# A change to a kernel

A Trainium2 kernel in raw Bass. Each change is traced through the code before it is run; then its result is given, and at the end why.

## The inputs

From the reference program:

~~~python
D_MODEL = 1024
BATCH = 1
SEQ = 256
DEPTH = 2
CHUNK = 64
PE_DIM = 256
EPS = 1e-6
M_HEADS = 4
M_DK = 256
M_DV = 256
M_QK = M_HEADS * M_DK
M_V = M_HEADS * M_DV
CONV_K = 4
R_HEADS = 4
R_DK = 256
R_DV = 512
R_QK = R_HEADS * R_DK
R_V = R_HEADS * R_DV
ROPE_BASE = 10000.0
D_FF = 4 * D_MODEL
IN_SIZES = (M_QK, M_QK, M_V, M_V, M_HEADS, M_HEADS, R_QK, R_QK, R_V, R_V, D_MODEL, D_MODEL)
N_IN = M_QK * 2 + M_V * 2 + M_HEADS * 2 + R_QK * 2 + R_V * 2 + D_MODEL * 2
F_GATE_OFFSET = M_QK * 2 + M_V * 2 + M_HEADS
GLA_HEADS = 4
GLA_VW = D_MODEL // 2
GLA_DV = GLA_VW // GLA_HEADS
GLA_KW = GLA_VW // 2
GLA_DK = GLA_KW // GLA_HEADS
GLA_LORA = 16
GLA_TAU = 16.0
GLA_CHUNK = 64
RWKV_W = D_MODEL - GLA_VW
RWKV_HEAD = 64
RWKV_HEADS = RWKV_W // RWKV_HEAD
RWKV_W_LORA = 32
RWKV_A_LORA = 32
RWKV_G_LORA = 96
RWKV_LNX_EPS = 64e-5
ATT_HEADS = 8
ATT_HEAD = D_MODEL // ATT_HEADS
IDX_HEADS = 8
IDX_DIM = 64
TOPK_MAX = 256
Q_BLOCK = 128
ROPE_THETA = 10000.0
NEG = -1e30
def setup_inputs(seed=0):
    out = dict(first_inputs(seed))
    for name, value in second_inputs(seed + 1).items():
        if name != "x":
            out[name + "_2"] = value
    return out
def setup_inputs(seed=0):
    import zlib
    import numpy as np
    out = dict(_drawn_inputs(seed))
    spreads = {}
    factors = {'conv_b': 5.812,
     'norm3_g': 3.933,
     'gla_a_b_2': 4.439,
     'gla_norm_g_2': 4.668,
     'rwkv_w2_2': 8.0,
     'rwkv_a0_2': 3.334,
     'rwkv_lnx_g_2': 2.856,
     'rwkv_lnx_b_2': 5.013}
    for name, (base, spread) in spreads.items():
        noise = np.random.default_rng([zlib.crc32(name.encode()), seed]).standard_normal(out[name].shape)
        drawn = base * np.exp(spread * noise) if base else spread * noise
        out[name] = __import__('jax').numpy.asarray(drawn.astype(out[name].dtype))
    for name, factor in factors.items():
        out[name] = (out[name] * factor).astype(out[name].dtype)
    return out
~~~

## The kernel

This version passes the check below. Parts that the changes do not touch are left out, as marked.

~~~python
from contextlib import ExitStack
import numpy as np
import concourse.bass as bass
from concourse import mybir
F32 = mybir.dt.float32
F32R = mybir.dt.float32r
U32 = mybir.dt.uint32
ALU = mybir.AluOpType
ACT = mybir.ActivationFunctionType
AXX = mybir.AxisListType.X
P = 128
D = 1024
S = 256
TT = S // P
KD = D // P
LAYERS = 2
CW = 512
KB = 4
TW = KB * CW
RAW = 4
SPLIT = 2
# ... lines 22 to 25 left out
NEG = 1e30
# ... lines 27 to 54 left out
COL = {}
_c = 0
for _name, _n in (("norm1", 8), ("norm2", 8), ("norm3", 8), ("bmqk", 16), ("brqk", 16), ("convw", 64), ("convb", 16),
                  ("bff1", 32), ("gatew", 64)):
    COL[_name] = _c
# ... lines 60 to 65 stand in the diff
                  ("one", 1)):
    CONST_A[_name] = (_c, _n)
# ... lines 68 to 85 left out
PEER_Q, PEER_UV = (16, 160), (20, 164)
# ... lines 87 to 95 left out
KEYS, PH, PK = 128, 8, 16
JH = KEYS // 2
PAIRS = JH // 2
GT = 4
HOT = 3
GROUPS = S // GT
EXPERT_PAIRS = 2 * PAIRS
# ... lines 103 to 121 left out
PAIRS_BEFORE = {_h: _p + (_u == UNITS - 1) for _p in GROUPS_IN for _u, _h in GROUPS_IN[_p]}
PAIR_OF = {_h: _p for _p in GROUPS_IN for _, _h in GROUPS_IN[_p]}
TOKENS_BEFORE = [GT * sum(PAIRS_BEFORE[_h] <= _p for _h in range(GROUPS)) for _p in range(EXPERT_PAIRS)]
WEIGHED = [_p for _p in range(EXPERT_PAIRS) if TOKENS_BEFORE[_p]]
# ... lines 126 to 168 left out
HALVES = tuple(slice(t * P, (t + 1) * P) for t in range(TT))
FT = EW // P
GP = GH // 2
CH = P // CHUNK_T
# ... lines 173 to 180 stand in the diff
EVEN_ACT = steps("side", "gates", "lnexp", "w", "a", "decays", "keys", "copied", "std")
# ... lines 182 to 184 left out
RW_PE = steps("bonus", "norm", "nat", "lr", "x0", *LEVEL_STEPS[2:], "z", "y")
# ... lines 186 to 192 left out
class Order:
    def __init__(self, eng, own):
        self.eng, self.own, self.count = eng, own, {}
    def __call__(self, ins, signal=None):
        s = self.own if signal is None else signal
        self.count[s] = self.count.get(s, 0) + 1
        ins.then_inc(s, 1)
        self.eng.wait_ge(s, self.count[s])
    def also(self, ins):
        self.count[self.own] = self.count.get(self.own, 0) + 1
        ins.then_inc(self.own, 1)
# ... lines 204 to 208 left out
class Common:
    def __init__(self, nc, ctx, weights):
        def sb(name, shape, dt=F32):
            return ctx.enter_context(nc.sbuf_tensor(name, shape, dt))
        def sem(name):
            return ctx.enter_context(nc.semaphore(name))
        self.weights = weights
        self.raw = sb("raw", [P, RAW, TW])
        self.w_hi = sb("w_hi", [P, SPLIT, TW], F32R)
        self.w_lo = sb("w_lo", [P, SPLIT, TW], F32R)
        self.x = sb("x", [P, TT, D])
        self.lead = sb("lead", [P, LEAD])
        self.act_hi = sb("act_hi", [P, KD, S], F32R)
        self.act_lo = sb("act_lo", [P, KD, S], F32R)
        self.ident = self.lead[:, 0:P]
        self.small = self.lead[:, P:P + SMALL]
        self.const_lead = self.lead[:, P + SMALL:P + SMALL + CONSTS_B - CONST_LEAD]
        self.psum = [ctx.enter_context(nc.psum_tensor(f"bank{b}", [P, CW], F32)) for b in range(8)]
        self.raw_loaded = [sem(f"raw_loaded{r}") for r in range(RAW)]
        self.hi_ready = sem("hi_ready")
        self.lo_ready = sem("lo_ready")
        self.tile_used = sem("tile_used")
        self.x_ready = sem("x_ready")
        self.out_stored = sem("out_stored")
def first_block(nc, ctx, m, x_in, rows, cols, bgate, p_t, w_pe, final_row, identity, consts_a):
    raw, w_hi, w_lo, x, act_hi, act_lo, ident, psum = m.raw, m.w_hi, m.w_lo, m.x, m.act_hi, m.act_lo, m.ident, m.psum
    raw_loaded, hi_ready, lo_ready, tile_used, x_ready = m.raw_loaded, m.hi_ready, m.lo_ready, m.tile_used, m.x_ready
    def sb(name, shape, dt=F32, stack=ctx):
        return stack.enter_context(nc.sbuf_tensor(name, shape, dt))
    def sem(name):
        return ctx.enter_context(nc.semaphore(name))
# ... lines 240 to 242 left out
        first, n = CONST_A[name]
# ... lines 244 to 251 left out
    mix_hi = sb("mix_hi", [P, 16, S], F32R, memory)
    mix_lo = sb("mix_lo", [P, 16, S], F32R, memory)
# ... lines 254 to 258 left out
    col = sb("col", [P, COLS_A], F32, memory)
# ... lines 260 to 292 left out
    col_loaded = sem("col_loaded")
# ... lines 294 to 299 left out
    std_ready = sem("std_ready")
    front_added = sem("front_added")
    half_done = sem("half_done")
    half_added = sem("half_added")
    xn_ready = sem("xn_ready")
# ... lines 305 to 310 stand in the diff
    lnf_ready = sem("lnf_ready")
# ... lines 312 to 318 left out
    tap_ready = sem("tap_ready")
    conv_done = sem("conv_done")
    mqk_ready = sem("mqk_ready")
    rqk_ready = sem("rqk_ready")
    score_done = sem("score_done")
    weighed_ready = sem("weighed_ready")
    y_done = sem("y_done")
    my_read = sem("my_read")
    ry_read = sem("ry_read")
    stats_ready = sem("stats_ready")
    hstd_ready = sem("hstd_ready")
    gated = sem("gated")
    y_ready = sem("y_ready")
    merged_ready = sem("merged_ready")
    sq_ready = sem("sq_ready")
    ff_hi = sem("ff_hi")
    ff_lo = sem("ff_lo")
# ... lines 336 to 342 left out
    with nc.Block() as block:
        @block.sync
        def _(sp):
# ... lines 346 to 348 left out
            with sp.Fori(1, LAYERS * TILES_A // RAW + 1) as n:
                for r in range(RAW):
                    sp.wait_ge(lo_ready, n * RAW + (r - RAW + 1))
                    sp.dma_start(raw[:, r, :], m.weights[n * RAW + r]).then_inc(raw_loaded[r], 16)
        @block.gpsimd
        def _(pool):
            pool.dma_start(ident, identity).then_inc(ident_loaded, 16)
            for layer in range(LAYERS):
                if layer:
                    pool.wait_ge(t_lo, layer * A_LAYER["t_lo"])
                pool.dma_start(col[:, :], cols[layer]).then_inc(col_loaded, 16)
                pool.dma_start(bgate_row[:, :], bgate[layer].partition_broadcast(P)).then_inc(col_loaded, 16)
                if layer == 0:
                    pool.dma_start(const_a[:, :], consts_a).then_inc(const_loaded, 16)
                for r in range(ROWS_A):
                    if layer and r < RROW:
                        wait_read(pool, ROW_CHUNK[ROWS_A - RROW + r], layer - 1)
                    if r >= RROW:
                        if r - RROW in GAIN_ROWS:
                            pool.wait_ge(y_ready, GAIN_ROWS[r - RROW] + layer * A_LAYER["y_ready"])
                        else:
                            wait_read(pool, ROW_CHUNK[r - RROW], layer)
                    if r == ROW_OF["ffb2", 0]:
                        pool.wait_ge(t_lo, T_MG + layer * A_LAYER["t_lo"])
                        pool.dma_start(wpe_sb, w_pe[layer]).then_inc(pe_loaded, 16)
                        pool.dma_start(pt_sb, p_t[layer]).then_inc(pe_loaded, 16)
                    pool.dma_start(row[:, r % RROW, :], rows[layer, r].partition_broadcast(P)).then_inc(row_loaded[r % RROW], 16)
            for r in range(2):
# ... lines 377 to 382 left out
        def _(pe):
            def mm2(dst, lh, ll, rh, first):
                nc.tensor.matmul(dst, lh, rh, start=first, stop=False)
                nc.tensor.matmul(dst, ll, rh, start=False, stop=False)
# ... lines 387 to 396 left out
            def natural(base, k0, c, per, hi, lo, ready, tiles, half):
                for j in range(per) if tiles is None else tiles:
                    k = k0 + j
# ... lines 400 to 418 stand in the diff
            def featured(base, k0, c, hi, lo, ready):
# ... lines 420 to 438 stand in the diff
                    for k in (2 * b, 2 * b + 1):
# ... lines 440 to 442 left out
                    last.then_inc(trans_done, 1)
            pe.wait_ge(ident_loaded, 16)
            for layer in range(LAYERS):
# ... lines 446 to 449 left out
                def nat(name, i, hi, lo, ready=None, tiles=None, half=None, warmth=0):
                    if tiles is None or 0 in tiles:
                        bank_free(CHUNK[name, i])
                        warm(2 * (CHUNK[name, i] % 2), warmth)
                    natural(base, TILE[name, i], CHUNK[name, i], PER_CHUNK[name], hi, lo, ready, tiles, half)
# ... lines 455 to 465 stand in the diff
                        for k in range(KD):
                            last = nc.tensor.transpose(psum[4 + k // 2][:, (k % 2) * S + t * P:(k % 2) * S + (t + 1) * P],
                                                       gate[:, t, k * P:(k + 1) * P], ident)
# ... lines 469 to 478 stand in the diff
                            ts = slice(t * P, (t + 1) * P)
# ... lines 480 to 486 stand in the diff
                pe.wait_ge(lf_ready, 1 + layer * A_LAYER["lf_ready"])
# ... lines 488 to 508 left out
                def attend(h0, width, values, qk_ready, v_chunk, y_read, between, warmth=0):
                    def outputs(h):
                        pe.wait_ge(weighed_ready, h0 + h + 1 + layer * A_LAYER["weighed_ready"])
# ... lines 512 to 518 left out
                        nc.tensor.matmul(psum[7][:, 0:width], w[:, 2 * P:3 * P], values(1, h), start=False, stop=True).then_inc(y_done, 1)
                    def scores(h):
                        if h >= 2:
                            pe.wait_ge(weighed_ready, h0 + h - 1 + layer * A_LAYER["weighed_ready"])
# ... lines 523 to 528 left out
                        last.then_inc(score_done, 1)
# ... lines 530 to 544 left out
                attend(0, MDV + 1, lambda t, h: val_m[:, t, h, :], mqk_ready, CHUNK["mv", 1], my_read,
                       lambda i, j: nat("mo", i, act_hi, act_lo, tiles=(j,)), warmth=2)
                nat("gm", 0, act_hi, act_lo)
                nat("gm", 1, act_hi, act_lo, tiles=(0,), warmth=3)
# ... lines 549 to 555 stand in the diff
                    feat("rqk", i, act_hi, act_lo)
                for i in range(4):
                    nat("rv", i, act_hi, act_lo)
                attend(HEADS, RDV, lambda t, h: val_r[:, t, h * RDV:(h + 1) * RDV], rqk_ready, CHUNK["rv", 3], ry_read,
                       lambda i, j: nat("rg", i, act_hi, act_lo, tiles=(j,)))
                nat("rg", 2, act_hi, act_lo)
                nat("rg", 3, act_hi, act_lo, warmth=3)
                nat("gr", 0, act_hi, act_lo)
# ... lines 564 to 580 stand in the diff
                for half, (one, two) in enumerate((("ffa1", "ffa2"), ("ffb1", "ffb2"))):
# ... lines 582 to 596 stand in the diff
                        for k in range(2):
                            last = nc.tensor.matmul(psum[4 + 2 * i + t][:, :], pt_sb[:, k, t * P:(t + 1) * P],
                                                    wpe_sb[:, k, i * CW:(i + 1) * CW], start=k == 0, stop=k == 1)
                last.then_inc(pe_mm, 1)
                nat("peg", 1, act_hi, act_lo, half=half_done)
                wait_read(pe, CHUNK["peg", 0], layer)
# ... lines 603 to 607 left out
        def _(act):
            def split_hi(base, k, free=True):
# ... lines 610 to 612 left out
                nc.scalar.activation(w_hi[:, k % SPLIT, :], raw[:, k % RAW, :], ACT.Copy).then_inc(hi_ready, 1)
# ... lines 614 to 635 left out
            for layer in range(LAYERS):
# ... lines 637 to 642 left out
                def norm(i):
# ... lines 644 to 647 left out
                    if i == 0:
                        act.wait_ge(col_loaded, layer * 32 + 32)
                        do(nc.scalar.activation(gw_hi[:, :, :].rearrange("p k n -> p (k n)"), col[:, COL["gatew"]:COL["gatew"] + 64], ACT.Copy), gw_split)
                    g0 = COL[f"norm{i + 1}"]
                    first = (T_H, T_H2, T_H3)[i]
                    for b in range(KD // 2):
                        act.wait_ge(trans_done, first + b + 1 + layer * A_LAYER["trans_done"])
# ... lines 655 to 661 stand in the diff
                        do(nc.scalar.activation(mix_hi[:, k0 + 2 * b:k0 + 2 * b + 2, :].rearrange("p k s -> p (k s)"),
                                                psum[4 + b][:, :], ACT.Copy), t_hi)
# ... lines 664 to 795 left out
                for i in range(2):
# ... lines 797 to 800 left out
                    for t in range(TT):
                        if i and t == 0:
                            act.wait_ge(half_done, 3 + layer * A_LAYER["half_done"])
# ... lines 804 to 812 left out
        def _(dve):
            def split_lo(base, k):
                dve.wait_ge(hi_ready, base + (k + 1))
                nc.vector.tensor_tensor(w_lo[:, k % SPLIT, :], raw[:, k % RAW, :], w_hi[:, k % SPLIT, :].bitcast(F32), ALU.subtract).then_inc(lo_ready, 1)
# ... lines 817 to 819 left out
            for layer in range(LAYERS):
# ... lines 821 to 830 left out
                def norm(i, name=None):
                    if i:
                        dve.wait_ge(half_done, i + layer * A_LAYER["half_done"])
# ... lines 834 to 839 left out
                    for t in range(TT):
                        dve.wait_ge(std_ready, TT * i + t + 1 + layer * A_LAYER["std_ready"])
# ... lines 842 to 845 left out
                    if i == 0:
                        dve.wait_ge(col_loaded, layer * 32 + 32)
                        dve.wait_ge(gw_split, 1 + layer * A_LAYER["gw_split"])
# ... lines 849 to 861 stand in the diff
                        ks = slice(k0 + 2 * b, k0 + 2 * b + 2)
                        do(V.tensor_tensor(mix_lo[:, ks, :].rearrange("p k s -> p (k s)"), psum[4 + b][:, :],
                                           mix_hi[:, ks, :].rearrange("p k s -> p (k s)").bitcast(F32), ALU.subtract), t_lo)
# ... lines 865 to 877 left out
                def convolve(i, a):
                    dve.wait_ge(tap_ready, 2 * i + a + 1 + layer * A_LAYER["tap_ready"])
                    for j in range(1, 4):
                        for f in (2 * a, 2 * a + 1):
                            w = COL["convw"] + 16 * j + 4 * i + f
                            ins = V.scalar_tensor_tensor(out=conv[:, f, :], in0=shifted[:, f, j:j + S], scalar=col[:, w:w + 1],
# ... lines 884 to 915 left out
                for h in range(HEADS):
                    m = psum[4 + h // 2][:, (h % 2) * S:(h % 2 + 1) * S]
                    for b, t, masked in ((0, 0, 1), (1, 1, 0), (2, 1, 1)):
                        dst, src = decayed[:, h, b, :], m[:, t * P:(t + 1) * P]
                        ins = V.tensor_tensor(dst, src, cst("mask"), ALU.add) if masked else V.tensor_copy(dst, src)
# ... lines 921 to 929 left out
                def weigh(h0, h, scale, weights_of):
                    dve.wait_ge(score_done, h0 + h + 1 + layer * A_LAYER["score_done"])
                    if h >= 2:
                        dve.wait_ge(y_done, h0 + h - 1 + layer * A_LAYER["y_done"])
# ... lines 934 to 945 left out
                def m_output(h):
                    dve.wait_ge(y_done, h + 1 + layer * A_LAYER["y_done"])
# ... lines 948 to 989 left out
                gating("mo", 0, 1, merged[:, :, 0:CW])
# ... lines 991 to 997 stand in the diff
                for i in range(2):
                    stream("bm", i)
                    taken("bm", i)
# ... lines 1001 to 1003 left out
                        do(V.tensor_tensor(merged[:, t, cs], psum[2 * (CHUNK["bm", i] % 2) + t][:, :], gate[:, t, cs], ALU.mult), read_dve if t else None)
# ... lines 1005 to 1024 left out
                def r_output(h):
                    dve.wait_ge(ry_read, h + 1 + layer * A_LAYER["ry_read"])
# ... lines 1027 to 1050 left out
                        gating("rg", 2, 4 + 3, pre)
                    gate_in("rg", i, pre)
# ... lines 1053 to 1067 stand in the diff
                        cs = slice(i * CW, (i + 1) * CW)
# ... lines 1069 to 1075 stand in the diff
                def residual(name, i):
# ... lines 1077 to 1085 left out
                for half, (one, two) in enumerate((("ffa1", "ffa2"), ("ffb1", "ffb2"))):
                    for i in range(4):
                        stream(one, i)
                        wait_read(dve, CHUNK[one, i], layer)
                        do(V.tensor_tensor(conv[:, :, :], conv[:, :, :], conv[:, :, :], ALU.mult), sq_ready)
                        dve.wait_ge(ff_hi, 4 * half + i + 1 + layer * A_LAYER["ff_hi"])
# ... lines 1092 to 1121 left out
            for t in range(TT):
                dve.wait_ge(std_ready, TT * 3 * LAYERS + t + 1)
# ... lines 1124 to 1127 left out
def second_block(nc, ctx, m, base, erows, ecols, lora_w, side_w, keys, ln_rows, consts_b, spill, out):
    raw, w_hi, w_lo, x, act_hi, act_lo, ident, psum = m.raw, m.w_hi, m.w_lo, m.x, m.act_hi, m.act_lo, m.ident, m.psum
    raw_loaded, hi_ready, lo_ready, tile_used = m.raw_loaded, m.hi_ready, m.lo_ready, m.tile_used
    V, A = nc.vector, nc.scalar
# ... lines 1132 to 1134 left out
    def sem(name):
        return ctx.enter_context(nc.semaphore(name))
# ... lines 1137 to 1140 left out
        first, n = CONST_B[name]
# ... lines 1142 to 1185 left out
    kk = sb("kk", [P, FT, S], F32, rw)
# ... lines 1187 to 1209 left out
    nat = {"a": nat_of(cw), "b": nat_of(pm), "k": nat_of(pinv), "v": nat_of(sgw)}
# ... lines 1211 to 1275 left out
    before = {}
# ... lines 1277 to 1280 left out
        before[_k] = holder.get(buffer[_k])
# ... lines 1282 to 1296 left out
    tr_hi = sem("b_tr_hi")
    tr_lo = sem("b_tr_lo")
    half_done = sem("b_half_done")
# ... lines 1300 to 1330 left out
    def wait_lo(eng, k):
        by_pool, count = LO_COUNT[k - base] if k >= base else (False, k + 1)
        eng.wait_ge(lo_pool if by_pool else lo_ready, count)
# ... lines 1334 to 1341 left out
        for layer in range(LAYERS):
# ... lines 1343 to 1364 left out
    def _(pool):
# ... lines 1366 to 1375 left out
        def lo(k):
            pool.wait_ge(hi_ready, k + 1)
            nc.gpsimd.tensor_tensor(lo_of(k), raw[:, k % RAW, :], hi_of(k).bitcast(F32), ALU.subtract).then_inc(lo_pool, 1)
# ... lines 1379 to 1384 left out
        def peer_layer(layer):
            first, g0 = base + PEER_UV[layer], GROUPS * layer
            def weigh(g):
                pool.wait_ge(hot_eq, g0 + g + 1)
# ... lines 1389 to 1413 left out
        peer_layer(1)
# ... lines 1415 to 1422 stand in the diff
            for _ in range(n):
# ... lines 1424 to 1426 left out
        def natural(name, i, tiles=(0, 1), split=None, half=None):
# ... lines 1428 to 1430 left out
            for j in tiles:
                k = k0 + j
# ... lines 1433 to 1451 stand in the diff
        def featured(name, i, split=None):
            c, k0 = CHUNK_B[name, i], base + TILE_B[name, i]
            if c >= 2:
                wait_read(pe, c - 2)
# ... lines 1456 to 1477 stand in the diff
                if ready is not None:
                    for _ in range(warmth[t]):
                        mm(psum[4][:, :].rearrange("p (k s) -> p k s", k=2)[:, :, HALVES[t]], ident, wide_ident[:, 0:2, :], start=True, stop=True)
                    pe.wait_ge(x_ready, normed(ready, t))
# ... lines 1482 to 1490 left out
        for g in range(2):
            for k in range(KD):
                dst, ws = psum[4][:, g * S:(g + 1) * S], slice(g * P, (g + 1) * P)
# ... lines 1494 to 1679 left out
        def peer_layer(layer, split):
# ... lines 1681 to 1691 left out
            tile, g0, p0, w0 = base + PEER_UV[layer], GROUPS * layer, EXPERT_PAIRS * layer, len(WEIGHED) * layer
# ... lines 1693 to 1703 left out
            def hidden(p):
# ... lines 1705 to 1713 left out
                def product(of, jj, by, **marks):
                    nonlocal done
                    ws = slice((2 * kk_ + jj) * P, (2 * kk_ + jj + 1) * P)
                    ins = mm(psum[4 + p % 2][:, jj * S:(jj + 1) * S], of[:, ws], by[:, kk_, :], **marks)
# ... lines 1718 to 1730 left out
            def output(o):
# ... lines 1732 to 1736 left out
                for group in [(t,) for t in range(TT)] if end else [tuple(range(TT))]:
                    parts = [(t, jj, c) for t in group for jj in range(2) for c in range(2)]
# ... lines 1739 to 1849 left out
        do = Order(act, act_own)
# ... lines 1851 to 1856 left out
        def stream(name, i, tiles=(0, 1)):
# ... lines 1858 to 2095 left out
        do = Order(dve, dve_own)
# ... lines 2097 to 2102 left out
        def stream(name, i, tiles=(0, 1)):
# ... lines 2104 to 2183 left out
            do(V.tensor_scalar(rkind[:, f, :], cst("half"), ecolumn("r_k", f), None, ALU.mult))
        dve.wait_ge(even_act, EVEN_ACT["decays"])
        do(V.scalar_tensor_tensor(out=qin[:, :, :], in0=gqk[:, 0:2, :], scalar=GDK ** -0.5, in1=eb[:, :, :], op0=ALU.mult, op1=ALU.mult))
# ... lines 2187 to 2474 left out
        def rope(dst, src, width, t, signal=None):
# ... lines 2476 to 2622 left out
    parts = {"cum": t >= p, "ones": np.ones((P, P)), "mask": np.where(t >= p, 0.0, NEG),
             "decay": np.concatenate(decay, 1) / 16.0, "cos": np.cos(ang.astype(np.float64)), "sin": np.sin(ang.astype(np.float64)), "headsel": sel,
             "eps": np.full((P, 1), EPS), "one": np.ones((P, 1))}
# ... lines 2626 to 2640 left out
        ws = {"bm": i["w_bm"][l], "br": i["w_br"][l], "out": i["w_out"][l], "ffa1": ff1[:, :2048], "ffa2": ff2[:2048],
              "ffb1": ff1[:, 2048:], "ffb2": ff2[2048:], "peg": i["w_pe_gate"][l]}
# ... lines 2643 to 2677 left out
    parts = {"same_head": same, "upto": (p <= t) & same, "strict_upto": np.concatenate([q < u, q <= u], 1),
             "diag2": p // GDK == np.arange(2 * P)[None, :] // GDV, "levels": np.concatenate(levels, 1), "eye64": q == u, "level0_t": (q % 2 == 0) & (u == q + 1),
             "keep": np.broadcast_to(np.arange(S) % CHUNK_T != 0, (P, S)), "half": p // RN == np.arange(2)[None, :],
             "iota": np.broadcast_to(np.arange(P), (P, P)), "causal": (np.arange(S) <= tok[:, :, None]).reshape(P, -1),
             "cos128": np.cos(angles(128)), "sin128": np.sin(angles(128)), "cos64": np.cos(angles(64)), "sin64": np.sin(angles(64)),
             "ln_eps": np.full((P, 1), LN_EPS), "lnx_eps": np.full((P, 1), LNX_EPS), "one": np.ones((P, 1))}
# ... lines 2684 to 2687 left out
    tiles = []
    for first in range(0, KEYS // 2, PAIRS):
# ... lines 2690 to 2711 left out
    for layer in range(LAYERS):
# ... lines 2713 to 2731 left out
    arrays, first = _first_block_arrays(i)
# ... lines 2733 to 2742 left out
~~~

## The check

Each version is built for the chip and then run in the instruction-level simulator with its race detector on. The run must end, and the outputs must be finite and agree with the reference within bounds. A version can fail by a data race, a semaphore race, a deadlock, NaN or inf, wrong values, a read of memory that it has not written, or a refusal by the build. The simulator fills memory that was never written with NaN and refuses most reads of bytes that still belong to an earlier tile.

## Change 1, to the kernel above

~~~diff
--- before.py
+++ after.py
@@ -60,6 +60,7 @@
     _c += _n
 COLS_A = _c
 T_H, T_YM, T_YR, T_MG, T_H2, T_H3 = 0, 4, 8, 16, 20, 24
+M_YM, M_YR, M_MG = 0, 4, 12
 CONST_A = {}
 _c = 0
 for _name, _n in (("cum", P), ("ones", P), ("mask", P), ("decay", HEADS * 384), ("cos", S), ("sin", S), ("headsel", HEADS * P),
@@ -173,8 +174,8 @@
 A_LAYER = {"conv_done": 8, "decay_ready": 4, "ff_hi": 8, "ff_lo": 8, "floor_ready": 1, "fm_ready": 1, "gate_mm": 5,
            "gated": 14, "gi_ready": 1, "gw_split": 2, "gz_ready": 1, "half_done": 3, "hstd_ready": 2, "lf_ready": 1,
            "lnf_ready": 1, "m_ready": 1, "merged_ready": 2, "mmask_ready": 4, "pe_mm": 1, "read_act": 16, "read_dve": 28,
-           "rqk_ready": 4, "ry_read": 4, "score_done": 8, "sq_ready": 8, "stats_ready": 2, "std_ready": 6, "t_hi": 28,
-           "t_lo": 28, "tap_ready": 8, "trans_done": 28, "weighed_ready": 8, "xn_ready": 6, "y_done": 8, "y_ready": 6}
+           "rqk_ready": 4, "ry_read": 4, "score_done": 8, "sq_ready": 8, "stats_ready": 2, "std_ready": 6, "n_hi": 24, "n_lo": 24, "t_hi": 16,
+           "t_lo": 16, "tap_ready": 8, "trans_done": 28, "weighed_ready": 8, "xn_ready": 6, "y_done": 8, "y_ready": 6}
 def steps(*names):
     return {name: i + 1 for i, name in enumerate(names)}
 EVEN_PE = steps("side", "la", "w", "a", "g", "scores", "keys", "kv", "o")
@@ -305,6 +306,8 @@
     trans_done = sem("trans_done")
     t_hi = sem("t_hi")
     t_lo = sem("t_lo")
+    n_hi = sem("n_hi")
+    n_lo = sem("n_lo")
     gw_split = sem("gw_split")
     gate_mm = sem("gate_mm")
     gz_ready = sem("gz_ready")
@@ -400,19 +403,37 @@
                     pe.wait_ge(hi_ready, base + (k + 1))
                     apart = half is not None and j == per - 1
                     for group in [(t,) for t in range(TT)] if apart else [tuple(range(TT))]:
-                        for kk in range(KB):
-                            ki, ws = j * KB + kk, slice(kk * CW, (kk + 1) * CW)
-                            if ready is not None and 0 in group:
-                                ready(j, kk)
-                            for t in group:
-                                ts = slice(t * P, (t + 1) * P)
-                                mm2(psum[2 * (c % 2) + t][:, :], hi[:, ki, ts], lo[:, ki, ts], w_hi[:, k % SPLIT, ws], ki == 0)
-                        pe.wait_ge(lo_ready, base + (k + 1))
-                        for kk in range(KB):
-                            ki, ws = j * KB + kk, slice(kk * CW, (kk + 1) * CW)
-                            for t in group:
-                                last = nc.tensor.matmul(psum[2 * (c % 2) + t][:, :], hi[:, ki, t * P:(t + 1) * P], w_lo[:, k % SPLIT, ws],
-                                                        start=False, stop=ki == per * KB - 1)
+                        if ready is not None:
+                            for kk in range(KB):
+                                ki, ws = j * KB + kk, slice(kk * CW, (kk + 1) * CW)
+                                ready.high(ki)
+                                for t in group:
+                                    nc.tensor.matmul(psum[2 * (c % 2) + t][:, :], hi[:, ki, t * P:(t + 1) * P], w_hi[:, k % SPLIT, ws],
+                                                     start=ki == 0, stop=False)
+                            pe.wait_ge(lo_ready, base + (k + 1))
+                            for kk in range(KB):
+                                ki, ws = j * KB + kk, slice(kk * CW, (kk + 1) * CW)
+                                for t in group:
+                                    nc.tensor.matmul(psum[2 * (c % 2) + t][:, :], hi[:, ki, t * P:(t + 1) * P], w_lo[:, k % SPLIT, ws],
+                                                     start=False, stop=False)
+                            for kk in range(KB):
+                                ki, ws = j * KB + kk, slice(kk * CW, (kk + 1) * CW)
+                                ready.low(ki)
+                                for t in group:
+                                    last = nc.tensor.matmul(psum[2 * (c % 2) + t][:, :], lo[:, ki, t * P:(t + 1) * P], w_hi[:, k % SPLIT, ws],
+                                                            start=False, stop=ki == per * KB - 1)
+                        else:
+                            for kk in range(KB):
+                                ki, ws = j * KB + kk, slice(kk * CW, (kk + 1) * CW)
+                                for t in group:
+                                    ts = slice(t * P, (t + 1) * P)
+                                    mm2(psum[2 * (c % 2) + t][:, :], hi[:, ki, ts], lo[:, ki, ts], w_hi[:, k % SPLIT, ws], ki == 0)
+                            pe.wait_ge(lo_ready, base + (k + 1))
+                            for kk in range(KB):
+                                ki, ws = j * KB + kk, slice(kk * CW, (kk + 1) * CW)
+                                for t in group:
+                                    last = nc.tensor.matmul(psum[2 * (c % 2) + t][:, :], hi[:, ki, t * P:(t + 1) * P], w_lo[:, k % SPLIT, ws],
+                                                            start=False, stop=ki == per * KB - 1)
                         if apart and 0 in group:
                             last.then_inc(half, 1)
                     last.then_inc(tile_used, 1)
@@ -420,19 +441,38 @@
                 for j in range(2):
                     k = k0 + j
                     pe.wait_ge(hi_ready, base + (k + 1))
-                    order = [(kk, f) for f in range(4) for kk in range(KB)] if ready is None else [(kk, f) for kk in range(KB) for f in range(4)]
-                    for kk, f in order:
-                        if ready is not None and f == 0:
-                            ready(j, kk)
-                        ki, ws = j * KB + kk, slice(kk * CW + f * P, kk * CW + (f + 1) * P)
-                        dst = psum[2 * (c % 2) + f // 2][:, (f % 2) * S:(f % 2 + 1) * S]
-                        nc.tensor.matmul(dst, w_hi[:, k % SPLIT, ws], hi[:, ki, :], start=ki == 0 and f % 2 == 0, stop=False)
-                        nc.tensor.matmul(dst, w_hi[:, k % SPLIT, ws], lo[:, ki, :], start=False, stop=False)
-                    pe.wait_ge(lo_ready, base + (k + 1))
-                    for kk, f in order:
-                        ki, ws = j * KB + kk, slice(kk * CW + f * P, kk * CW + (f + 1) * P)
-                        dst = psum[2 * (c % 2) + f // 2][:, (f % 2) * S:(f % 2 + 1) * S]
-                        last = nc.tensor.matmul(dst, w_lo[:, k % SPLIT, ws], hi[:, ki, :], start=False, stop=ki == KD - 1 and f % 2 == 1)
+                    by_block = [(kk, f) for kk in range(KB) for f in range(4)]
+                    if ready is not None:
+                        for kk, f in by_block:
+                            ki, ws = j * KB + kk, slice(kk * CW + f * P, kk * CW + (f + 1) * P)
+                            if f == 0:
+                                ready.high(ki)
+                            dst = psum[2 * (c % 2) + f // 2][:, (f % 2) * S:(f % 2 + 1) * S]
+                            nc.tensor.matmul(dst, w_hi[:, k % SPLIT, ws], hi[:, ki, :], start=ki == 0 and f % 2 == 0, stop=False)
+                        pe.wait_ge(lo_ready, base + (k + 1))
+                        for kk, f in by_block:
+                            ki, ws = j * KB + kk, slice(kk * CW + f * P, kk * CW + (f + 1) * P)
+                            dst = psum[2 * (c % 2) + f // 2][:, (f % 2) * S:(f % 2 + 1) * S]
+                            nc.tensor.matmul(dst, w_lo[:, k % SPLIT, ws], hi[:, ki, :], start=False, stop=False)
+                        for kk, f in by_block:
+                            ki, ws = j * KB + kk, slice(kk * CW + f * P, kk * CW + (f + 1) * P)
+                            if f == 0:
+                                ready.low(ki)
+                            dst = psum[2 * (c % 2) + f // 2][:, (f % 2) * S:(f % 2 + 1) * S]
+                            last = nc.tensor.matmul(dst, w_hi[:, k % SPLIT, ws], lo[:, ki, :], start=False, stop=ki == KD - 1 and f % 2 == 1)
+                    else:
+                        for f in range(4):
+                            for kk in range(KB):
+                                ki, ws = j * KB + kk, slice(kk * CW + f * P, kk * CW + (f + 1) * P)
+                                dst = psum[2 * (c % 2) + f // 2][:, (f % 2) * S:(f % 2 + 1) * S]
+                                nc.tensor.matmul(dst, w_hi[:, k % SPLIT, ws], hi[:, ki, :], start=ki == 0 and f % 2 == 0, stop=False)
+                                nc.tensor.matmul(dst, w_hi[:, k % SPLIT, ws], lo[:, ki, :], start=False, stop=False)
+                        pe.wait_ge(lo_ready, base + (k + 1))
+                        for f in range(4):
+                            for kk in range(KB):
+                                ki, ws = j * KB + kk, slice(kk * CW + f * P, kk * CW + (f + 1) * P)
+                                dst = psum[2 * (c % 2) + f // 2][:, (f % 2) * S:(f % 2 + 1) * S]
+                                last = nc.tensor.matmul(dst, w_lo[:, k % SPLIT, ws], hi[:, ki, :], start=False, stop=ki == KD - 1 and f % 2 == 1)
                     last.then_inc(tile_used, 1)
             def transposes(src, blocks, first=0):
                 for b in range(first // 2, (first + blocks) // 2):
@@ -455,11 +495,31 @@
                 def feat(name, i, hi, lo, ready=None):
                     bank_free(CHUNK[name, i])
                     featured(base, TILE[name, i], CHUNK[name, i], hi, lo, ready)
-                def by_bank(first):
-                    def wait(j, kk):
-                        if kk % 2 == 0:
-                            pe.wait_ge(t_lo, first + (j * KB + kk) // 2 + 1 + layer * A_LAYER["t_lo"])
-                    return wait
+                class Mixed:
+                    def __init__(self, first):
+                        self.first = first
+                    def high(self, ki):
+                        if ki % 2 == 0:
+                            pe.wait_ge(t_hi, self.first + ki // 2 + 1 + layer * A_LAYER["t_hi"])
+                    def low(self, ki):
+                        if ki % 2 == 0:
+                            pe.wait_ge(t_lo, self.first + ki // 2 + 1 + layer * A_LAYER["t_lo"])
+                class Normed:
+                    def __init__(self, i):
+                        self.first = KD * i
+                    def high(self, ki):
+                        pe.wait_ge(n_hi, self.first + ki + 1 + layer * A_LAYER["n_hi"])
+                    def low(self, ki):
+                        pe.wait_ge(n_lo, self.first + ki + 1 + layer * A_LAYER["n_lo"])
+                class Squared:
+                    def __init__(self, half):
+                        self.first = 4 * half
+                    def high(self, ki):
+                        if ki % KB == 0:
+                            pe.wait_ge(ff_hi, self.first + ki // KB + 1 + layer * A_LAYER["ff_hi"])
+                    def low(self, ki):
+                        if ki % KB == 0:
+                            pe.wait_ge(ff_lo, self.first + ki // KB + 1 + layer * A_LAYER["ff_lo"])
                 def normed(i):
                     for t in range(TT):
                         pe.wait_ge(xn_ready, TT * i + t + 1 + layer * A_LAYER["xn_ready"])
@@ -469,10 +529,7 @@
                             if t == TT - 1 and k % 2:
                                 last.then_inc(trans_done, 1)
                 normed(0)
-                def input_gates(j, kk):
-                    by_bank(T_H)(j, kk)
-                    if j == 0 or kk < KB - 1:
-                        return
+                def input_gates():
                     pe.wait_ge(gw_split, 2 + layer * A_LAYER["gw_split"])
                     for t in range(TT):
                         for k in range(KD):
@@ -480,7 +537,8 @@
                             last = mm3(psum[6][:, t * 8:t * 8 + 8], act_hi[:, k, ts], act_lo[:, k, ts], gw_hi[:, k, :],
                                        gw_lo[:, k, :], k == 0, k == KD - 1)
                     last.then_inc(gate_mm, 1)
-                feat("mqk", 0, act_hi, act_lo, input_gates)
+                feat("mqk", 0, act_hi, act_lo, Normed(0))
+                input_gates()
                 feat("mqk", 1, act_hi, act_lo)
                 if layer == 0:
                     pe.wait_ge(const_loaded, 16)
@@ -549,7 +607,7 @@
                 pe.wait_ge(y_ready, 2 + layer * A_LAYER["y_ready"])
                 transposes(lambda k, t: y[:, t, k * P:(k + 1) * P], KD)
                 nat("gm", 1, act_hi, act_lo, tiles=(1,))
-                nat("bm", 0, mix_hi, mix_lo, by_bank(T_YM), warmth=1)
+                nat("bm", 0, mix_hi, mix_lo, Mixed(M_YM), warmth=1)
                 nat("bm", 1, mix_hi, mix_lo)
                 lead_in(4)
                 for i in range(4):
@@ -564,17 +622,17 @@
                 pe.wait_ge(y_ready, 6 + layer * A_LAYER["y_ready"])
                 transposes(lambda k, t: y[:, t, k * P:(k + 1) * P], KD)
                 nat("gr", 1, act_hi, act_lo)
-                pe.wait_ge(t_lo, T_YR + 4 + layer * A_LAYER["t_lo"])
+                pe.wait_ge(t_lo, M_YR + 4 + layer * A_LAYER["t_lo"])
                 transposes(lambda k, t: y[:, t, D + k * P:D + (k + 1) * P], KD)
-                nat("br", 0, mix_hi, mix_lo, by_bank(T_YR))
+                nat("br", 0, mix_hi, mix_lo, Mixed(M_YR))
                 nat("br", 1, mix_hi, mix_lo, tiles=(0, 1, 2))
                 pe.wait_ge(merged_ready, 1 + layer * A_LAYER["merged_ready"])
                 transposes(lambda k, t: merged[:, t, k * P:(k + 1) * P], KB)
                 nat("br", 1, mix_hi, mix_lo, tiles=(3,))
-                nat("out", 0, mix_hi, mix_lo, by_bank(T_MG), tiles=(0,))
+                nat("out", 0, mix_hi, mix_lo, Mixed(M_MG), tiles=(0,))
                 pe.wait_ge(merged_ready, 2 + layer * A_LAYER["merged_ready"])
                 transposes(lambda k, t: merged[:, t, k * P:(k + 1) * P], KB, KB)
-                nat("out", 0, mix_hi, mix_lo, by_bank(T_MG), tiles=(1,))
+                nat("out", 0, mix_hi, mix_lo, Mixed(M_MG), tiles=(1,))
                 nat("out", 1, mix_hi, mix_lo, half=half_done)
                 warm(4, 1)
                 normed(1)
@@ -582,15 +640,12 @@
                     if half:
                         lead_in(4)
                     for i in range(4):
-                        feat(one, i, act_hi, act_lo, by_bank(T_H2) if half == 0 and i == 0 else None)
-                    def up_half(j, kk):
-                        if kk == 0:
-                            pe.wait_ge(ff_lo, 4 * half + j + 1 + layer * A_LAYER["ff_lo"])
+                        feat(one, i, act_hi, act_lo, Normed(1) if half == 0 and i == 0 else None)
                     for i in range(2):
-                        nat(two, i, mix_hi, mix_lo, up_half, half=half_done if half and i else None)
+                        nat(two, i, mix_hi, mix_lo, None if i else Squared(half), half=half_done if half and i else None)
                 warm(4, 2)
                 normed(2)
-                nat("peg", 0, act_hi, act_lo, by_bank(T_H3))
+                nat("peg", 0, act_hi, act_lo, Normed(2))
                 pe.wait_ge(pe_loaded, layer * 32 + 32)
                 for i in range(2):
                     for t in range(TT):
@@ -655,7 +710,7 @@
                         for k in (2 * b, 2 * b + 1):
                             ins = nc.scalar.activation(act_hi[:, k, :], psum[4 + b][:, (k % 2) * S:(k % 2 + 1) * S], ACT.Copy,
                                                        scale=col[:, g0 + k:g0 + k + 1])
-                            do(ins, t_hi if k % 2 else None)
+                            do(ins, n_hi)
                 def mixed(first, k0, banks=range(KD // 2)):
                     for b in banks:
                         act.wait_ge(trans_done, first + b + 1 + layer * A_LAYER["trans_done"])
@@ -849,13 +904,11 @@
                         V.tensor_tensor(gw_lo[:, :, :].rearrange("p k n -> p (k n)"), col[:, COL["gatew"]:COL["gatew"] + 64],
                                         gw_hi[:, :, :].rearrange("p k n -> p (k n)").bitcast(F32), ALU.subtract).then_inc(gw_split, 1)
                     g0 = COL[f"norm{i + 1}"]
-                    first = (T_H, T_H2, T_H3)[i]
-                    for b in range(KD // 2):
-                        dve.wait_ge(t_hi, first + b + 1 + layer * A_LAYER["t_hi"])
-                        for k in (2 * b, 2 * b + 1):
-                            do(V.scalar_tensor_tensor(out=act_lo[:, k, :], in0=psum[4 + b][:, (k % 2) * S:(k % 2 + 1) * S],
-                                                      scalar=col[:, g0 + k:g0 + k + 1], in1=act_hi[:, k, :].bitcast(F32),
-                                                      op0=ALU.mult, op1=ALU.subtract), t_lo if k % 2 else None)
+                    for k in range(KD):
+                        dve.wait_ge(n_hi, KD * i + 2 * (k // 2) + 2 + layer * A_LAYER["n_hi"])
+                        do(V.scalar_tensor_tensor(out=act_lo[:, k, :], in0=psum[4 + k // 2][:, (k % 2) * S:(k % 2 + 1) * S],
+                                                  scalar=col[:, g0 + k:g0 + k + 1], in1=act_hi[:, k, :].bitcast(F32),
+                                                  op0=ALU.mult, op1=ALU.subtract), n_lo)
                 def mixed(first, k0, banks=range(KD // 2)):
                     for b in banks:
                         dve.wait_ge(t_hi, first + b + 1 + layer * A_LAYER["t_hi"])
@@ -991,7 +1044,7 @@
                 split_lo(base, TILE["gm", 0] + 1 + SPLIT)
                 gating("mo", 1, 2, merged[:, :, CW:D])
                 gate_in("gm", 0, pre)
-                mixed(T_YM, 0)
+                mixed(M_YM, 0)
                 stream("gm", 1)
                 dve.wait_ge(gated, 3 + layer * A_LAYER["gated"])
                 gate_in("gm", 1, pre)
@@ -1053,15 +1106,15 @@
                 gating("rg", 3, 4 + 4, pre)
                 stream("gr", 0)
                 gate_in("gr", 0, pre)
-                mixed(T_YR, 0)
+                mixed(M_YR, 0)
                 stream("gr", 1)
                 dve.wait_ge(gated, 9 + layer * A_LAYER["gated"])
                 gate_in("gr", 1, pre)
-                mixed(T_YR + 4, KD)
+                mixed(M_YR + 4, KD)
                 for i in range(2):
                     stream("br", i, left=i)
                     if i:
-                        mixed(T_MG, 0, (0, 1))
+                        mixed(M_MG, 0, (0, 1))
                     taken("br", i)
                     dve.wait_ge(gated, 10 + layer * A_LAYER["gated"])
                     for t in range(TT):
@@ -1069,7 +1122,7 @@
                         do(V.tensor_tensor(pre[:, t, :], psum[2 * (CHUNK["br", i] % 2) + t][:, :], gate[:, t, cs], ALU.mult), read_dve if t else None)
                         do(V.tensor_tensor(merged[:, t, cs], merged[:, t, cs], pre[:, t, :], ALU.add), merged_ready if t else None)
                 split_lo(base, TILE["out", 0] + 1)
-                mixed(T_MG, 0, (2, 3))
+                mixed(M_MG, 0, (2, 3))
                 def add(name, i, t, signal):
                     cs = slice(i * CW, (i + 1) * CW)
                     do(V.tensor_tensor(x[:, t, cs], x[:, t, cs], psum[2 * (CHUNK[name, i] % 2) + t][:, :], ALU.add), signal)
@@ -1415,8 +1468,11 @@
     @block.tensor
     def _(pe):
         mm = nc.tensor.matmul
-        def halves_of(ki, split):
-            if split is not None and ki % 2 == 0:
+        def high_of(ki, split):
+            if ki % 2 == 0:
+                pe.wait_ge(tr_hi, split + ki // 2 + 1)
+        def low_of(ki, split):
+            if ki % 2 == 0:
                 pe.wait_ge(tr_lo, split + ki // 2 + 1)
         wide_ident = ident.unsqueeze(1).broadcast_to([P, CW // P, P])
         def warm(bank, n):
@@ -1433,19 +1489,30 @@
                 pe.wait_ge(hi_ready, k + 1)
                 apart = half is not None and j == 1
                 for group in [(t,) for t in range(TT)] if apart else [tuple(range(TT))]:
-                    for kk_ in range(KB):
-                        ki, ws = j * KB + kk_, slice(kk_ * CW, (kk_ + 1) * CW)
-                        if 0 in group:
-                            halves_of(ki, split)
-                        for t in group:
-                            dst = psum[2 * (c % 2) + t][:, :]
-                            mm(dst, act_hi[:, ki, HALVES[t]], w_hi[:, k % SPLIT, ws], start=ki == 0, stop=False)
-                            mm(dst, act_lo[:, ki, HALVES[t]], w_hi[:, k % SPLIT, ws], start=False, stop=False)
-                    wait_lo(pe, k)
-                    for kk_ in range(KB):
-                        ki, ws = j * KB + kk_, slice(kk_ * CW, (kk_ + 1) * CW)
-                        for t in group:
-                            last = mm(psum[2 * (c % 2) + t][:, :], act_hi[:, ki, HALVES[t]], w_lo[:, k % SPLIT, ws], start=False, stop=ki == KD - 1)
+                    blocks = [(j * KB + kk_, slice(kk_ * CW, (kk_ + 1) * CW)) for kk_ in range(KB)]
+                    if split is not None:
+                        for ki, ws in blocks:
+                            high_of(ki, split)
+                            for t in group:
+                                mm(psum[2 * (c % 2) + t][:, :], act_hi[:, ki, HALVES[t]], w_hi[:, k % SPLIT, ws], start=ki == 0, stop=False)
+                        wait_lo(pe, k)
+                        for ki, ws in blocks:
+                            for t in group:
+                                mm(psum[2 * (c % 2) + t][:, :], act_hi[:, ki, HALVES[t]], w_lo[:, k % SPLIT, ws], start=False, stop=False)
+                        for ki, ws in blocks:
+                            low_of(ki, split)
+                            for t in group:
+                                last = mm(psum[2 * (c % 2) + t][:, :], act_lo[:, ki, HALVES[t]], w_hi[:, k % SPLIT, ws], start=False, stop=ki == KD - 1)
+                    else:
+                        for ki, ws in blocks:
+                            for t in group:
+                                dst = psum[2 * (c % 2) + t][:, :]
+                                mm(dst, act_hi[:, ki, HALVES[t]], w_hi[:, k % SPLIT, ws], start=ki == 0, stop=False)
+                                mm(dst, act_lo[:, ki, HALVES[t]], w_hi[:, k % SPLIT, ws], start=False, stop=False)
+                        wait_lo(pe, k)
+                        for ki, ws in blocks:
+                            for t in group:
+                                last = mm(psum[2 * (c % 2) + t][:, :], act_hi[:, ki, HALVES[t]], w_lo[:, k % SPLIT, ws], start=False, stop=ki == KD - 1)
                     if apart and 0 in group:
                         last.then_inc(half, 1)
                 last.then_inc(tile_used, 1)
@@ -1456,22 +1523,28 @@
             for j in range(2):
                 k = k0 + j
                 pe.wait_ge(hi_ready, k + 1)
-                for f in range(4):
-                    for kk_ in range(KB):
-                        ki = j * KB + kk_
+                place = lambda f: psum[2 * (c % 2) + f // 2][:, (f % 2) * S:(f % 2 + 1) * S]
+                if split is not None:
+                    parts = [(j * KB + kk_, f, slice(kk_ * CW + f * P, kk_ * CW + (f + 1) * P)) for kk_ in range(KB) for f in range(4)]
+                    for ki, f, ws in parts:
                         if f == 0:
-                            halves_of(ki, split)
-                        ws = slice(kk_ * CW + f * P, kk_ * CW + (f + 1) * P)
-                        dst = psum[2 * (c % 2) + f // 2][:, (f % 2) * S:(f % 2 + 1) * S]
-                        mm(dst, w_hi[:, k % SPLIT, ws], act_hi[:, ki, :], start=ki == 0 and f % 2 == 0, stop=False)
-                        mm(dst, w_hi[:, k % SPLIT, ws], act_lo[:, ki, :], start=False, stop=False)
-                wait_lo(pe, k)
-                for f in range(4):
-                    for kk_ in range(KB):
-                        ki = j * KB + kk_
-                        ws = slice(kk_ * CW + f * P, kk_ * CW + (f + 1) * P)
-                        dst = psum[2 * (c % 2) + f // 2][:, (f % 2) * S:(f % 2 + 1) * S]
-                        last = mm(dst, w_lo[:, k % SPLIT, ws], act_hi[:, ki, :], start=False, stop=ki == KD - 1 and f % 2 == 1)
+                            high_of(ki, split)
+                        mm(place(f), w_hi[:, k % SPLIT, ws], act_hi[:, ki, :], start=ki == 0 and f % 2 == 0, stop=False)
+                    wait_lo(pe, k)
+                    for ki, f, ws in parts:
+                        mm(place(f), w_lo[:, k % SPLIT, ws], act_hi[:, ki, :], start=False, stop=False)
+                    for ki, f, ws in parts:
+                        if f == 0:
+                            low_of(ki, split)
+                        last = mm(place(f), w_hi[:, k % SPLIT, ws], act_lo[:, ki, :], start=False, stop=ki == KD - 1 and f % 2 == 1)
+                else:
+                    parts = [(j * KB + kk_, f, slice(kk_ * CW + f * P, kk_ * CW + (f + 1) * P)) for f in range(4) for kk_ in range(KB)]
+                    for ki, f, ws in parts:
+                        mm(place(f), w_hi[:, k % SPLIT, ws], act_hi[:, ki, :], start=ki == 0 and f % 2 == 0, stop=False)
+                        mm(place(f), w_hi[:, k % SPLIT, ws], act_lo[:, ki, :], start=False, stop=False)
+                    wait_lo(pe, k)
+                    for ki, f, ws in parts:
+                        last = mm(place(f), w_lo[:, k % SPLIT, ws], act_hi[:, ki, :], start=False, stop=ki == KD - 1 and f % 2 == 1)
                 last.then_inc(tile_used, 1)
         def transposes(src, ready=None, warmth=(0, 0), halves=range(TT)):
             for t in halves:
~~~

### Trace

1. Hunks in order.
- Constants: M_YM, M_YR, M_MG = 0, 4, 12 are added. A_LAYER gains n_hi and n_lo at 24, and t_hi and t_lo drop from 28 to 16.
- Semaphores n_hi and n_lo are created.
- `natural` and `featured` (first block): with `ready`, three passes (hi·w_hi, hi·w_lo, lo·w_hi) into banks 0-3. Without it, the old order.
- `by_bank` becomes Mixed, Normed and Squared. `input_gates` moves after feat mqk 0.
- Call sites: mqk, bm, br, out, ffa1, two and peg take the new objects; one PE wait uses M_YR.
- ACT norm: each k signals n_hi. DVE norm: waits on n_hi, signals n_lo per k.
- DVE `mixed` calls: T_ becomes M_.
- Second block: `halves_of` splits into `high_of` (tr_hi) and `low_of` (tr_lo); `natural` and `featured` get three passes.

2. Counts. Does each layer produce what A_LAYER states? ACT norm gives 8 n_hi per call and three norms give 24. DVE norm gives 8 n_lo, also 24. Mixed: ym has 4 banks, yr 4 + 4, mg 2 + 2, so 16 each on t_hi and t_lo. All four constants agree.

3. DVE norm trips. k=0 waits n_hi ≥ 2, k=1 also 2, k=4 waits 6, k=7 waits 8. For i=2 in layer 1, k=7 waits 16+8+24 = 48, which is the final total. Both ACT reads of bank 4+k//2 are complete before DVE reads it, so the bank rule of the Trainium skill's PSUM page (ACT and VectorE must not touch one bank × quadrant at once) is kept for this pair. In act_hi, block k is written before DVE reads it.

4. PE Normed. `high(0)` waits n_hi ≥ 1, `high(7)` waits 8; `low(7)` waits n_lo ≥ 8. The first pass reads only act_hi, the second act_hi and w_lo after `lo_ready`, the third act_lo. Each operand has its wait. Tile j=0 covers ki 0-3 and j=1 covers 4-7.

5. Accumulation flags. In `featured` with `by_block`, kk=0 issues f=0 with start, f=1 without, f=2 with start, f=3 without. Does f=1 add to stale data? f=0's start cleared the whole bank's bits, and f=1 writes the other columns, so it overwrites. The stop moved to the last of the third pass, and `tile_used` follows that pass, so w_hi is not released early.

6. Squared. `two` with i=0 has tiles j=0..3 and ki 0..15; `ki % KB == 0` waits ff_hi at 4*half + j + 1, then ff_lo likewise. i=1 has no ready but follows i=0 on the PE queue, where all four were met. The dropped `0 in group` test matters only when `half` is set together with `ready`; `half` goes with i=1 only, where ready is None.

7. `input_gates` after feat. Banks 4-7 held the transposes; gates write psum[6]. Could DVE still read bank 6? `low(7)` demanded n_lo ≥ 8, so every DVE read of banks 4-7 is complete, ACT's before those. gw_split ≥ 2 precedes n_lo on DVE. Whether DVE waits for gate_mm ahead of splitting tile 1 is in left-out lines; that is not decided here.

8. Mixed on PE and DVE. M_YM: PE waits t_hi and t_lo 1..4. M_YR: 5..12, and the PE wait `M_YR + 4` = 8 is right for the first half of yr. M_MG: 13..16. The visible ACT `mixed` takes trans_done offsets, still 28 per layer, so its T_ arguments stay valid.

9. Second block. `high_of(ki, split)` waits tr_hi at split + ki//2 + 1, the same index as tr_lo. The tr_hi increments are left out, so their count per bank cannot be verified. The flags follow the same pattern as step 5.

10. Remaining readers of the renumbered semaphores. The gpsimd block is printed and not in the diff. It has two waits on t_lo.
- `pool.wait_ge(t_lo, T_MG + layer * A_LAYER["t_lo"])`, with T_MG = 16 still: before, 16 meant norm1 + ym + yr. Now 16 is the end of mg, and layer 1 asks 32, also reached. The wait is later than before. It guards the wpe_sb and pt_sb loads and the ffb2 row, both needed only after mg, so it stalls nothing for ever.
- `pool.wait_ge(t_lo, layer * A_LAYER["t_lo"])`, before `pool.dma_start(col[:, :], cols[layer])`: in layer 1 this was 28. T_H3 = 24, so 28 meant the last DVE `act_lo` write of norm3. Now it is 16, met when DVE finishes `mixed(M_MG, 0, (2, 3))`.

11. What still reads `col` of layer 0 after t_lo = 16? `col` is one buffer, `[P, COLS_A]`. norm(1) and norm(2) read it on ACT (`scale=col[:, g0 + k:g0 + k + 1]`) and DVE (`scalar=col[:, g0 + k:g0 + k + 1]`). Both norms come after the out projection, hence after mg. COL also holds bff1.

12. Does anything else on the Pool queue hold the DMA back? Before the layer-1 `col` DMA, Pool has issued all ROWS_A rows of layer 0. The last row's own wait is `wait_read(pool, ROW_CHUNK[r - RROW], layer)`, or a y_ready for a gain row: a chunk RROW rows before the end. The waits for the last RROW chunks of layer 0 (`ROW_CHUNK[ROWS_A - RROW + r], layer - 1`) stand in layer 1's row loop, after the `col` DMA. ROWS_A, RROW and the row list are left out. Still, no such wait names norm3's reads; only a wait on peg chunk reads could imply them, and with several row slots the last guard lies before those.

13. So in layer 1 the DMA into `col` is issued with no order against norm3's ACT and DVE reads of layer 0, and probably norm2's too. The write may land first, giving layer-1 gains to layer 0. With the detector on, the unordered write and reads are reported before any output is compared. The old value 28 was what closed this pair; the new n_lo, which now carries norm3's completion, is not waited on by Pool.

14. Weighing. The count arithmetic, accumulation flags and new PE waits hold. The one break is the release of `col`: t_lo lost its norm increments while Pool's wait kept the name, and this gap exists on every schedule. Wrong values would follow from the same fault, but later. The forecast is a data race on `col`; the unseen row list is the main uncertainty.

Verdict before the run: it fails with a data race (chance of passing: 7 in 100).

### Result

The version failed with a data race.

~~~text
RaceCondition: Single-core race (core 0)
READ(col) without proper synchronization with prior op WRITE(col) that updates col_loaded to 48, but this READ only waited on col_loaded >= 32. The prior op is SDMA packets on SWDGE queue 0 (qPoolDynamic) engines 0,1,2,3,4,5,6,7,8,9,10,11,12,13,14,15 (#30 on engine 0).
Prior Instruction I-156 :  PL DMACopy wait:S[t_lo]>=16 out=[dt.float32@col_set:[[232, 128], [1, 232]]] in=[dt.float32@cols_set+29696:[[232, 128], [1, 232]]] queue=qPoolDynamic mode=Copy oob_is_err=True cce_op=AluOpType.bypass single_packet=False ant_dge_precooked=False  update:S[col_loaded]+=16
Current Instruction I-8356 : ACT Activation wait:S[trans_done]>=21 out=[dt.float32r@act_hi_set:[[2048, 128], [1, 256]]] in=[dt.float32@bank4_set:[[512, 128], [1, 256]], 0, dt.float32@col_set+8:[[232, 128], [1, 1]], 0] func=ActivationFunctionType.Copy  update:S[n_hi]++1
~~~

## Trying a fix

Steps 10 to 13 found this. Pool's layer-1 `col` load is I-156, behind `t_lo>=16`; ACT's layer-0 norm2 read is I-8356, at `trans_done>=21`. The guard needs norm3's completion, `n_lo` at 24. The `T_MG` wait has the same slip: the end of yr is now `M_MG`.

~~~diff
--- before.py
+++ after.py
@@ -359,5 +359,5 @@
             for layer in range(LAYERS):
                 if layer:
-                    pool.wait_ge(t_lo, layer * A_LAYER["t_lo"])
+                    pool.wait_ge(n_lo, layer * A_LAYER["n_lo"])
                 pool.dma_start(col[:, :], cols[layer]).then_inc(col_loaded, 16)
                 pool.dma_start(bgate_row[:, :], bgate[layer].partition_broadcast(P)).then_inc(col_loaded, 16)
@@ -373,5 +373,5 @@
                             wait_read(pool, ROW_CHUNK[r - RROW], layer)
                     if r == ROW_OF["ffb2", 0]:
-                        pool.wait_ge(t_lo, T_MG + layer * A_LAYER["t_lo"])
+                        pool.wait_ge(t_lo, M_MG + layer * A_LAYER["t_lo"])
                         pool.dma_start(wpe_sb, w_pe[layer]).then_inc(pe_loaded, 16)
                         pool.dma_start(pt_sb, p_t[layer]).then_inc(pe_loaded, 16)
~~~

`n_lo` reaches 24 with DVE's last norm3 read of layer 0, and DVE waited for `n_hi` 24 first, so the `col` reads of both engines precede the load, as under the old 28. `M_MG` gives 12 and 28, the same events as the old 16 and 44. Both waits can be met, so no new deadlock is expected. The remaining risk is a left-out wait on `t_lo` or `t_hi`, or the unseen `tr_hi` counts of the second block. Chance of passing: 86 in 100.

The patched version passed the check.

The run confirms that the patched version passes the check; it was not run on a chip. The `n_lo` wait cures the fault: it asks for norm3's last DVE write, as the old 28 did, and gives up no part of the change. The `M_MG` wait restores the former release at the end of yr, but no run tested that hunk alone. That every `col` reader comes before that point rests partly on left-out lines.

## Why change 1 failed

The rule comes from the code: where nothing but waits orders an overwrite of a buffer, those waits must together cover every reader of its old contents. A count guards an event only where reaching the count implies the event, and moving increments to another semaphore changes what the count implies. Before the change, `t_lo` at 28 was the end of norm3, since DVE's norm signalled it after waiting on ACT's; that closed both engines' norm reads of `col`. The same order is missing on a chip: layer 0 could normalise with layer-1 gains.

The trace in hindsight. The forecast was right, and steps 10 to 13 decided it. Step 1 has a slip that changes nothing: `Squared` replaces `up_half`, while `by_bank` becomes `Mixed` and `Normed`. Step 13 put norm3 first and norm2 as "probably"; the message names norm2, and norm3 is open too, since its reads come later still. Step 12 rested on the unseen row list; the message settles that no row wait ordered the load after norm2's read. Step 10's view that the `T_MG` wait stalls nothing also rested on unseen rows, and no run tested it to its end. The doubts of steps 7 and 9, on `gate_mm` and the `tr_hi` count, are settled for the simulator by the patched version, which passed.

To carry over. When increments move from one semaphore to another, find every wait on the old name, in unedited engine blocks too, and check which events its value now implies.
